# A change to a kernel

A Trainium2 kernel in raw Bass. Each change is traced through the code before it is run; then its result is given, and at the end why.

## The inputs

From the reference program:

~~~python
D_MODEL = 1024
BATCH = 1
SEQ = 512
DEPTH = 1
CHUNK = 64
D_MIX = D_MODEL
LRU_WIDTH = D_MIX // 4
LRU_HEADS = 4
LRU_HEAD_DIM = LRU_WIDTH // LRU_HEADS
CONV_WIDTH = 4
LRU_C = 8.0
FOX_WIDTH = D_MIX // 2
FOX_HEAD_DIM = 64
FOX_HEADS = FOX_WIDTH // FOX_HEAD_DIM
Q_BLOCK = 128
RWKV_WIDTH = D_MIX - LRU_WIDTH - FOX_WIDTH
RWKV_HEAD_DIM = 64
RWKV_HEADS = RWKV_WIDTH // RWKV_HEAD_DIM
DECAY_RANK = 32
AAA_RANK = 32
GATE_RANK = 64
N_GROUPS = 4
EXPERTS_PER_GROUP = 4
N_EXPERTS = N_GROUPS * EXPERTS_PER_GROUP
TOP_K = 2
D_EXPERT = 256
NORM_EPS = 1e-6
GN_EPS = 64e-5
LRU_COLS = 2 * LRU_WIDTH
FOX_COLS = 3 * FOX_WIDTH + FOX_HEADS
RWKV_COLS = 3 * RWKV_WIDTH + DECAY_RANK + AAA_RANK + GATE_RANK
D_IN = LRU_COLS + FOX_COLS + RWKV_COLS
DEPTH_2 = 2
CHUNK_2 = 128
RET_HEADS = 4
RET_QK_DIM = 128
RET_V_DIM = 256
RET_QK_WIDTH = RET_HEADS * RET_QK_DIM
RET_V_WIDTH = RET_HEADS * RET_V_DIM
GMLP_GROUPS = 4
GMLP_WIDTH = D_MODEL
GMLP_GROUP_DIM = GMLP_WIDTH // GMLP_GROUPS
def setup_inputs(seed=0):
    out = dict(first_inputs(seed))
    for name, value in second_inputs(seed + 1).items():
        if name != "x":
            out[name + "_2"] = value
    return out
def setup_inputs(seed=0):
    import zlib
    import numpy as np
    out = dict(_drawn_inputs(seed))
    spreads = {}
    factors = {'lru_ba': 8.0,
     'lru_bx': 8.0,
     'lru_norm_g': 3.165,
     'fox_qnorm_g': 3.039,
     'fox_knorm_g': 4.147,
     'fox_norm_g': 3.015,
     'rwkv_w2': 8.0,
     'rwkv_a0': 3.407,
     'rwkv_kk': 4.609,
     'rwkv_ka': 3.477,
     'rwkv_ln_g': 5.893,
     'rwkv_ln_b': 8.0,
     'norm2_g': 3.059,
     'router_gb': 3.899,
     'router_eb': 5.293,
     'b_ada_2': 3.19,
     'norm1_2': 8.0,
     'norm2_2': 6.185,
     'bs_gmlp_2': 4.513,
     'vnorm_gmlp_2': 28.388,
     'b_pool_2': 51.645,
     'pool_scale_2': 3.768,
     'final_norm_2': 7.975}
    for name, (base, spread) in spreads.items():
        noise = np.random.default_rng([zlib.crc32(name.encode()), seed]).standard_normal(out[name].shape)
        drawn = base * np.exp(spread * noise) if base else spread * noise
        out[name] = __import__('jax').numpy.asarray(drawn.astype(out[name].dtype))
    for name, factor in factors.items():
        out[name] = (out[name] * factor).astype(out[name].dtype)
    return out
~~~

## The kernel

This version passes the check below. Parts that the changes do not touch are left out, as marked.

~~~python
from contextlib import ExitStack, contextmanager
import concourse.bass as bass
import numpy as np
from concourse import mybir
F32 = mybir.dt.float32
F32R = mybir.dt.float32r
I32 = mybir.dt.int32
ALU = mybir.AluOpType
ACT = mybir.ActivationFunctionType
AX = mybir.AxisListType
P = 128
TOK = 512
TB = TOK // P
D = 1024
# ... lines 15 to 17 left out
EPS = 1e-6
GN_EPS = 64e-5
IN1_PAIRS, OUT1_PAIRS = 6, 2
GROUPS, PER_GROUP = 4, 4
# ... lines 22 to 25 left out
W_COLS = GROUPS * PER_GROUP + 1
# ... lines 27 to 35 left out
ADA_FIRST, ADA_SLOTS = 16, 3
# ... lines 37 to 40 left out
CH = 64
NCH = TOK // CH
HEADS = 4
# ... lines 44 to 48 left out
    out, at = {}, 0
# ... lines 50 to 53 left out
V1, V1_COLS = _places([
    ("norm1", 8), ("conv_w", 8), ("conv_b", 2), ("lru_ba", 2), ("lru_bx", 2), ("lru_lambda", 2),
    ("lru_norm", 2), ("fox_fb", 1), ("fox_qn", 1), ("fox_kn", 1), ("fox_norm", 4), ("mu", 7),
    ("w0", 2), ("a0", 2), ("kk", 2), ("ka", 2), ("rk", 2), ("ln_g", 2), ("ln_b", 2), ("norm2", 8),
    ("c", 8), ("inv_freq", 1), ("sign", 1), ("final", 8), ("router_b", 20), ("router_w", 160), ("decay_k", 4),
    ("inv_count", 64), ("ranks", 4), ("blk_end", 3), ("blk_no", 3), ("step", STAIRS), ("step4", STAIRS),
    ("step12", STAIRS), ("slot", TB)])
# ... lines 61 to 67 stand in the diff
def down_slab(x):
    return 3 * x + 4 if x < EXPERT_STEPS - 1 else MOE_SLABS - 1
# ... lines 70 to 98 left out
def build(nc, t):
    with ExitStack() as whole:
        def sb(name, shape, dt=F32, ctx=whole):
            return ctx.enter_context(nc.sbuf_tensor("sb_" + name, shape, dt))
# ... lines 103 to 108 left out
        h_hi = sb("h_hi", [P, KT, TOK], F32R)
        h_lo = sb("h_lo", [P, KT, TOK], F32R)
# ... lines 111 to 113 left out
        T = sb("T", [P, 4, TOK])
        ident = sb("ident", [P, P])
# ... lines 116 to 118 left out
        pd = [whole.enter_context(nc.psum_tensor(f"pd{i}", [P, TOK], F32)) for i in range(4)]
        px = [whole.enter_context(nc.psum_tensor(f"px{i}", [P, TOK], F32)) for i in range(4)]
# ... lines 121 to 123 left out
        slab_done = [sem(f"slab_done{j}") for j in range(2)]
        slab_out = [sem(f"slab_out{j}") for j in range(2)]
# ... lines 126 to 131 left out
        ada_used, c_row_loaded, c_row_ready = sem("ada_used"), sem("c_row_loaded"), sem("c_row_ready")
# ... lines 133 to 142 left out
        def v1(name, i=0, rows=slice(0, P)):
            return vec[rows, V1[name].start + i:V1[name].start + i + 1]
# ... lines 145 to 154 left out
        def remainder(pool, m, j):
            pool.wait_ge(w_hi_ready[j], m + 1)
            pool.tensor_tensor(w_lo[j][:], raw[j][:], w_hi[j][:].bitcast(F32),
                               ALU.subtract).then_inc(w_lo_ready[j], 1)
# ... lines 159 to 185 left out
        def slab_piece(pe, j, k, hi, lo, at=None):
            for f in range(2):
                cols = slice(k * SLAB_COLS + f * P, k * SLAB_COLS + f * P + P)
                out = pd[(2 * j if at is None else at) + f][:]
                pe.matmul(out, w_hi[j][:, cols], hi[:, k], start=(k == 0), stop=False)
                pe.matmul(out, w_hi[j][:, cols], lo[:, k], start=False, stop=False)
                last = pe.matmul(out, w_lo[j][:, cols], hi[:, k], start=False, stop=(k == KT - 1))
            if k == KT - 1:
                last.then_inc(slab_done[j], 1)
# ... lines 195 to 248 left out
        def norm_add(dve, u, sq, added, which=(1, 2)):
# ... lines 250 to 391 left out
        def norm_vector(dve, v, u, sq, gain, shift=None, m=None):
# ... lines 393 to 415 left out
        W = over("W", w_hi[0], 0, [P, 2 * KT, TOK])
        def ada_dot(dve, slot, rounds, tiles, row, into):
            dve.wait_ge(ada_loaded[slot], 16 * rounds + 16)
            dve.tensor_tensor_reduce(tiles[slot], tiles[slot], row, 1.0, 0.0, ALU.mult, ALU.add,
                                     into).then_inc(ada_used, 1)
        Y = sb("Y", [P, KT, TOK])
        stage = ExitStack()
        M = sb("M", [P, 36, TOK], ctx=stage)
        fl = sb("fl", [P, TOK], ctx=stage)
        c1 = sb("c1", [P, C1_COLS], ctx=stage)
        blk = sb("blk", [P, P], ctx=stage)
        small = sb("small", [P, 88], ctx=stage)
# ... lines 428 to 434 left out
        CT, YS = b_s, k_s
# ... lines 436 to 439 left out
        X, XT = (Y[:, n:n + 2].rearrange("p a (t n) -> p (a t) n", t=2) for n in (0, 4))
# ... lines 441 to 443 left out
        lru_x, lru_g, lb_sum = M[:, 0:2], M[:, 14:16], M[:, 30:32]
        gelu = lru_g
        xc, li, la = Y[:, 6:8], M[:, 18:20], M[:, 16:18]
        lr, lb = W[:, 2:4], W[:, 8:10]
        lh = lr
        lru_sqr = W[:, 4:6]
        ln_c, ln_v, ln_p = M[:, 32:34], M[:, 34:36], M[:, 10:12]
# ... lines 451 to 459 stand in the diff
        c_row_first = M[:, 18:20].rearrange("p a n -> p (a n)")
        def qz(h):
            return H[:, h]
        def kz(h):
            return xT[:, 4 + h // 2] if h % 2 == 0 else W[:, 12 + h // 2]
# ... lines 465 to 467 left out
        def cc(name):
            return c1[:, C1[name]]
# ... lines 470 to 476 left out
        def stage_sem(name):
            stage_sems.append(nc.alloc_semaphore(name=name))
            return stage_sems[-1]
        c_loaded = stage_sem("c_loaded")
        shifted, lora_in, lora_gate_in, lora_w, lora_a, lora_g = (stage_sem(n) for n in (
            "shifted", "lora_in", "lora_gate_in", "lora_w", "lora_a", "lora_g"))
        dec_out, gate_a, gate_g = stage_sem("dec_out"), stage_sem("gate_a"), stage_sem("gate_g")
        kk_raw, kk_sq, kk_sum, kk_root = stage_sem("kk_raw"), stage_sem("kk_sq"), stage_sem("kk_sum"), stage_sem("kk_root")
        bonus_in, bonus_sum, cum_ready, prev_ready = (stage_sem(n) for n in (
            "bonus_in", "bonus_sum", "cum_ready", "prev_ready"))
        decays, scaled = stage_sem("decays"), stage_sem("scaled")
        tr_done, tr_out = stage_sem("tr_done"), stage_sem("tr_out")
        gram_done, gram_out, x0_out, x0_ready = (stage_sem(n) for n in (
            "gram_done", "gram_out", "x0_out", "x0_ready"))
        ct_ready, ct_x, ct_x_out, x_ct_x, x_next = (stage_sem(n) for n in (
            "ct_ready", "ct_x", "ct_x_out", "x_ct_x", "x_next"))
        seq_w, seq_w_out, seq_u, seq_u_out, seq_s, seq_s_out, seq_o, seq_o_out = (stage_sem(n) for n in (
            "seq_w", "seq_w_out", "seq_u", "seq_u_out", "seq_s", "seq_s_out", "seq_o", "seq_o_out"))
        ln_mean, ln_cen, ln_sq, ln_var, ln_root, y_rwkv = (stage_sem(n) for n in (
            "ln_mean", "ln_cen", "ln_sq", "ln_var", "ln_root", "y_rwkv"))
        lru_xc, lru_gates, lru_acts, lru_sqrt_in, lru_b, lru_val, lru_sq, lru_sum, lru_root, y_lru = (
# ... lines 498 to 506 stand in the diff
            "fox_sq", "fox_root", "fox_scaled", "fox_turned", "y_fox", "fl_in"))
        qk_norm, sc_inv, o_out, o_late = (stage_sem(n) for n in ("qk_norm", "sc_inv", "o_out", "o_late"))
# ... lines 509 to 513 left out
        qz_zero, c_row_first_loaded, c_row_first_ready = (stage_sem(n) for n in (
            "qz_zero", "c_row_first_loaded", "c_row_first_ready"))
# ... lines 516 to 529 stand in the diff
        @block.sync
        def _(sp):
# ... lines 532 to 534 left out
            sp.dma_start(ident[:], t["ident"]).then_inc(vec_loaded, 16)
# ... lines 536 to 540 left out
            sp.dma_start(blk[:], t["blk"]).then_inc(c_loaded, 16)
# ... lines 542 to 544 left out
            def load_ada(first, count):
                for n in range(first, first + count):
                    if n < ADA_SLOTS:
                        sp.wait_ge(scaled, 2)
                    else:
                        sp.wait_ge(ada_used, n - ADA_SLOTS + 1)
                    sp.dma_start(ada_first[n % ADA_SLOTS], t["ada"][n]).then_inc(ada_first_loaded[n % ADA_SLOTS], 16)
# ... lines 552 to 555 left out
            load_ada(0, 3)
            load(4, 1)
# ... lines 558 to 582 stand in the diff
            pool.memset(H[64:65, 0:8:2], 1.0).then_inc(qz_ones, 1)
            pool.memset(H[0:64, 1:8:2], 0.0).then_inc(qz_zero, 1)
            pool.wait_ge(qz_zero, 2)
            pool.memset(H[0:1, 1:8:2], 1.0).then_inc(qz_ones, 1)
            pool.wait_ge(qz_ones, 2)
            remainder(pool, IN1_PAIRS, 0)
        @block.tensor
        def _(pe):
# ... lines 591 to 602 left out
            lora = cc("lora")
# ... lines 604 to 672 left out
            def first_product(n):
# ... lines 674 to 677 left out
                if n >= TB:
                    pe.wait_ge(x_next, n - TB + 1)
# ... lines 680 to 685 left out
            def second_products(n):
                b = n % TB
                pe.wait_ge(ct_x_out, n + 1)
                if n >= 2:
                    pe.wait_ge(x_next, n - 1)
                for h in range(HEADS):
# ... lines 692 to 740 stand in the diff
                pe.wait_ge(seq_s_out, c + 1)
# ... lines 742 to 786 left out
            def chunk_s(c):
# ... lines 788 to 790 left out
                for j in range(2):
                    last = pe.matmul(seq_so[:, j * P:(j + 1) * P], b_tok[rows, b, j * P:(j + 1) * P],
# ... lines 793 to 818 stand in the diff
            chunk_u(2)
# ... lines 820 to 842 stand in the diff
                for j in range(2):
                    pe.matmul((seq_wu, seq_so)[j][:], blk[:], OT[:, j], start=True, stop=True).then_inc(ln_mean, 1)
# ... lines 845 to 852 left out
            def lru_sums(j):
                pe.wait_ge(lru_sq, j + 1)
                for b in range(TB):
                    last = pe.matmul(seq_wu[:, b:b + 1], lru_sqr[:, j, b * P:(b + 1) * P], ones[:, 0:1],
                                     start=False, stop=(j == 1 and b == TB - 1), skip_group_check=True)
                if j == 1:
                    last.then_inc(lru_sum, 1)
# ... lines 860 to 875 left out
            def scores(n):
                h, qb = UNITS[n]
                if n >= 2:
                    pe.wait_ge(sc_exp, n - 1)
# ... lines 880 to 891 stand in the diff
                pe.matmul(out[:, keys - P:keys], ident[:], maskneg, start=False, stop=True).then_inc(sc_done, 1)
# ... lines 893 to 898 stand in the diff
                    last = pe.transpose(turn_bank[n % 2][:, b * P:(b + 1) * P], probs[:, n % 4, b * P:(b + 1) * P],
                                        ident[:])
# ... lines 901 to 915 left out
            for n in range(len(UNITS) + 3):
# ... lines 917 to 932 left out
                if n == 6:
# ... lines 934 to 941 stand in the diff
                    spread_ln(n - 25)
# ... lines 943 to 950 left out
        def _(act):
# ... lines 952 to 960 left out
            def store(m, j, dst):
                act.wait_ge(slab_done[j], m + 1)
# ... lines 963 to 968 left out
            act.wait_ge(slab_done[0], 1)
            act.copy(A[:, 6], pd[0][:])
            act.wait_ge(fl_in, 1)
            act.activation(fl[0:8], pd[1][0:8], ACT.Identity,
                           bias=v1("fox_fb", rows=slice(0, 8))).then_inc(slab_out[0], 1)
# ... lines 974 to 976 left out
            act.copy(T[32:64, 3], A[32:64, 6]).then_inc(lora_in, 1)
            act.activation(T[64:128, 3], A[64:128, 6], ACT.Sigmoid).then_inc(lora_gate_in, 1)
# ... lines 979 to 989 left out
            for j in range(2):
                act.wait_ge(kk_raw, j + 1)
                act.activation(T[:, j], kk[:, j], ACT.Square).then_inc(kk_sq, 1)
            for j in range(2):
# ... lines 994 to 998 left out
                act.activation(QR[:, j, 0], b_s[:, j], ACT.Exp, scale=LOG_DECAY).then_inc(decays, 1)
            store(1, 0, A[:, 0:2])
            split(act, 2, 0)
            for j in range(2):
                act.wait_ge(kk_sum, j + 1)
                act.activation(T[:, j], px[2 + j][:], ACT.Sqrt).then_inc(kk_root, 1)
# ... lines 1005 to 1018 left out
            def store_tokens(m, j):
                act.wait_ge(slab_done[j], m + 1)
# ... lines 1021 to 1024 left out
            def store_late(m, j, dst):
                act.wait_ge(slab_done[j], m + 1)
# ... lines 1027 to 1043 stand in the diff
                    act.wait_ge(x_ct_x, n - 1)
                act.copy(YS[:, n % 2, 0:HEADS * CH], pd[n % 2][:, 0:HEADS * CH]).then_inc(ct_x_out, 1)
# ... lines 1046 to 1051 left out
                if n == 1:
# ... lines 1053 to 1056 left out
                    a(act.activation(small[:, 20:22], small[:, 20:22], ACT.Ln, bias=1.0))
                    a(act.activation(small[:, 22:24], lam, ACT.Relu, scale=-1.0))
                    for j in range(2):
                        a(act.activation(soft[:, j:j + 1], small[:, 20 + j:21 + j], ACT.Identity,
# ... lines 1061 to 1093 stand in the diff
            def decay(j):
                act.wait_ge(lru_acts, 2)
                act.activation(la[:, j], lr[:, j], ACT.Exp, scale=small[:, 18 + j:19 + j])
                act.activation(lb[:, j], lr[:, j], ACT.Tanh, scale=small[:, 16 + j:17 + j]).then_inc(lru_b, 1)
            def chunk_out(c):
# ... lines 1099 to 1123 stand in the diff
                if n >= 4:
                    act.wait_ge(sc_pv, n - 3)
                act.copy(probsT[:, n % 4, 0:keys], turn_bank[n % 2][:, 0:keys]).then_inc(sc_tr_out, 1)
            def weighted_out(n):
                h, i = UNITS[n][0], n // 8
                if n < LATE:
                    act.wait_ge(sc_pv, n + 1)
                    act.wait_ge(sc_inv, n + 1)
                    act.activation(o_tok[i][:, h * CH:(h + 1) * CH], out_bank[n % 2][:, 0:CH], ACT.Copy,
                                   scale=small[:, 40 + n % 4:41 + n % 4]).then_inc(o_out, 1)
                if h == 7:
                    out_there(act, n)
                    act.activation(o_sq, o_tok[i], ACT.Square,
                                   accum_out=small[:, 44 + i:45 + i]).then_inc(fox_sq, 1)
            def block_roots(i, count):
                act.wait_ge(fox_sq, i + count)
                act.activation(small[:, 48 + i:48 + i + count], small[:, 44 + i:44 + i + count], ACT.Sqrt, bias=EPS,
                               scale=1.0 / 512).then_inc(fox_root, 1)
            for n in range(len(UNITS) + 4):
                if n < len(UNITS):
# ... lines 1144 to 1148 left out
                    act.activation(probs[:, n % 4, 0:keys], pd[n % 2][:, 0:keys], ACT.Exp,
                                   bias=small[:, 32 + n % 4:33 + n % 4],
                                   accum_out=small[:, 36 + n % 4:37 + n % 4]).then_inc(sc_exp, 1)
# ... lines 1152 to 1155 left out
                if n == len(UNITS) + 1:
                    act.preload_act_table(ACT.Sqrt)
                if n >= 4:
                    weighted_out(n - 4)
# ... lines 1160 to 1171 stand in the diff
                    block_roots(0, 2)
                    act.wait_ge(sums_out, 1)
                    act.activation(small[:, 64:68], small[:, 64:68], ACT.Sqrt, bias=EPS, scale=1.0 / 256)
                    act.activation(small[:, 68:84], small[:, 68:84], ACT.Sqrt, bias=GN_EPS,
                                   scale=1.0 / CH).then_inc(ln_root, 1)
# ... lines 1177 to 1181 left out
        def _(dve):
            v = steps["vector"] = Steps(dve, vector_steps)
            dve.wait_ge(vec_loaded, 48)
            def ada_begin(n):
                    dve.wait_ge(ada_first_loaded[n % ADA_SLOTS], 16 * (n // ADA_SLOTS) + 16)
                    tile = ada_first[n % ADA_SLOTS]
                    dve.tensor_tensor_reduce(tile, tile, c_row_first, 1.0, 0.0, ALU.mult, ALU.add,
                                             mod[:, n:n + 1]).then_inc(ada_used, 1)
# ... lines 1190 to 1210 left out
            for j in range(2):
                v(dve.tensor_scalar(kk[:, j], A[:, 2 + j], v1("kk", j), None, ALU.mult), kk_raw, j + 1)
            dve.wait_ge(gate_a, 2)
# ... lines 1214 to 1224 stand in the diff
                v(dve.reciprocal(T[:, j], T[:, j]))
                v(dve.tensor_tensor(kk[:, j], kk[:, j], T[:, j], ALU.mult))
# ... lines 1227 to 1232 stand in the diff
            for j in range(2):
                dve.wait_ge(decays, j + 1)
# ... lines 1235 to 1255 left out
                dve.tensor_tensor(tiles(X[:, b]), tiles(X[:, b]), four(cc("eye")), ALU.add)
                v(dve.tensor_tensor(tiles(XT[:, b]), tiles(XT[:, b]), four(cc("eye")), ALU.add), x0_ready, b + 1)
            levels = cc("levels")
            def mask(n):
                lv, b = n // TB, n % TB
                m = four(levels[:, lv * CH:(lv + 1) * CH])
                v(dve.tensor_tensor(tiles(CT[:, n % 2, 0:HEADS * CH]), G[:, 4 * b:4 * b + 4, 0:CH], m, ALU.mult),
                  ct_ready, n + 1)
            def update(n):
                b = n % TB
# ... lines 1266 to 1273 stand in the diff
                    return
                ins = dve.scalar_tensor_tensor(xc[:, j, s:TOK], lru_x[:, j, 0:TOK - s],
                                               v1("conv_w", 2 * (3 - s) + j), xc[:, j, s:TOK], ALU.mult, ALU.add)
                if s < 3:
                    v(ins)
                else:
                    v(ins, lru_xc, j + 1)
            mask(0)
            mask(1)
            for n in range(TB * INVERSE_LEVELS):
# ... lines 1284 to 1289 left out
                if n < ADA_FIRST:
                    ada_begin(n)
                if n == 3:
                    dve.wait_ge(fl_soft, 1)
# ... lines 1294 to 1299 stand in the diff
            dve.memset(S_old, 0.0)
            dve.memset(S_bd[1], 0.0)
            v(dve.memset(S_bd[0], 0.0), seq_s_out, 1)
            half = [slice(0, TOK // 2), slice(TOK // 2, TOK)]
            quarter = [slice(n * P, (n + 1) * P) for n in range(4)]
            def lb_one(j):
                dve.wait_ge(lru_b, j + 1)
                v(dve.tensor_scalar(lb_sum[:, j], lb[:, j], 1.0, None, ALU.add))
            def lb_over(j, u):
# ... lines 1309 to 1322 stand in the diff
            def lru_scale(j):
# ... lines 1324 to 1327 left out
            def lru_times(j):
                dve.wait_ge(lru_gelu, 2)
# ... lines 1330 to 1334 left out
            def chunk_u_out(c):
                rows = slice((c % 2) * CH, (c % 2 + 1) * CH)
                dve.wait_ge(seq_u, c + 1)
                if c:
                    dve.wait_ge(seq_o, c)
                v(dve.tensor_copy(U_sb[rows], seq_wu[rows, 256:512]), seq_u_out, c + 1)
                for j in range(2):
                    last = dve.tensor_scalar(S_old[:, j * P:(j + 1) * P], S_bd[c % 2][:, j * P:(j + 1) * P],
                                             d_end[:, j, c:c + 1], None, ALU.mult)
                v(last)
            def chunk_s_out(c):
                dve.wait_ge(seq_s, c + 1)
                for j in range(2):
                    for u in range(2):
                        head, cols = slice(64 * u, 64 * u + 64), slice(j * P + 64 * u, j * P + 64 * u + 64)
                        last = dve.scalar_tensor_tensor(S_bd[(c + 1) % 2][head, cols], seq_so[head, cols],
                                                        d_end[head, j, c:c + 1], S_old[head, cols],
# ... lines 1352 to 1387 stand in the diff
                  ln_cen, j + 1)
# ... lines 1389 to 1400 left out
            def block_out(i, bank):
                dve.wait_ge(fox_turned, i + 1)
                b = UNITS[8 * i][1]
                gain = vec[:, V1["fox_norm"]].unsqueeze(2).to_broadcast([P, 4, P])
                v(dve.tensor_tensor(Y[:, 2:6, b * P:(b + 1) * P], bank[:].rearrange("p (k n) -> p k n", k=4), gain,
                                    ALU.mult), y_fox, i + 1)
            def weighted_out(n):
                h, i = UNITS[n][0], n // 8
                dve.wait_ge(sc_pv, n + 1)
                dve.tensor_scalar(o_tok[i][:, h * CH:(h + 1) * CH], out_bank[n % 2][:, 0:CH],
                                  small[:, 40 + n % 4:41 + n % 4], None, ALU.mult).then_inc(o_late, 1)
            for n in range(len(UNITS) + 4):
                c = BESIDE + n
                if n < len(UNITS):
                    keys = (UNITS[n][1] + 1) * P
                    dve.wait_ge(sc_done, n + 1)
                    if n >= 4:
# ... lines 1418 to 1424 stand in the diff
                    chunk_w_out(c)
                if n >= LATE + 4:
                    weighted_out(n - 4)
                if 1 <= n <= len(UNITS):
# ... lines 1429 to 1432 left out
                    v(dve.reciprocal(small[:, 40 + p % 4:41 + p % 4], small[:, 36 + p % 4:37 + p % 4]), sc_inv, p + 1)
# ... lines 1434 to 1460 stand in the diff
                    block_inverses(0, 2)
                    dve.wait_ge(ln_root, 1)
                    v(dve.reciprocal(small[:, 64:84], small[:, 64:84]), sums_out, 2)
# ... lines 1464 to 1485 left out
        V, QK, MG = (sb(n, [P, KT, TOK]) for n in ("V", "QK", "MG"))
# ... lines 1487 to 2328 left out
        def _(dve):
# ... lines 2330 to 2508 left out
            for l in range(LAYERS):
# ... lines 2510 to 2575 left out
                def branch_product(at, i, part=None):
# ... lines 2577 to 2583 left out
                    if part is not None:
                        ins.then_inc(branch_part, 1)
                        dve.wait_ge(branch_part, 8 * l + part + 1)
                        for f in range(2):
                            to = MG[:, bass.ds(2 * i + f, 1)]
# ... lines 2589 to 2618 left out
                for k in range(KT):
# ... lines 2620 to 2622 left out
                    bias = b_sgu[:, (k // 2) * P:(k // 2 + 1) * P].unsqueeze(1).to_broadcast([P, TB, P])
# ... lines 2624 to 2674 left out
                def up_down(q, last_group=False):
# ... lines 2676 to 2680 left out
                    dve.wait_ge(ada_used, ADA_FIRST + ADA_COLS * l + ADA_RING * (ADA_EARLY + 1) + ADA_RING * q)
# ... lines 2682 to 2707 left out
def constants():
# ... lines 2709 to 2711 left out
    before, upto, eye = (a.astype(np.float32) for a in (cs < cq, cs <= cq, cs == cq))
    level = []
    for n in range(INVERSE_LEVELS + 1):
        m = 1 << n
        level.append(((cq // (2 * m) == cs // (2 * m)) & (cq // m % 2 == 1) & (cs // m % 2 == 0)).astype(np.float32))
# ... lines 2717 to 2724 stand in the diff
    rel = pos[None, :] - pos[:, None]
    dec = [np.where(rel >= 0, np.exp(log_gamma[h] * np.maximum(rel, 0)), 0).astype(f) for h in range(HEADS)]
    dec_q = [np.broadcast_to(np.exp(log_gamma[h] * (pos + 1)).astype(f), (P, P)) for h in range(HEADS)]
    dec_k = np.exp(log_gamma[None, :] * (P - 1 - pos[:, None])).astype(f)
# ... lines 2729 to 2783 left out
    for name, src in (("norm1", "norm1_g"), ("conv_w", "conv_w"), ("conv_b", "conv_b"), ("lru_ba", "lru_ba"),
                      ("lru_bx", "lru_bx"), ("lru_lambda", "lru_lambda"), ("lru_norm", "lru_norm_g"),
                      ("fox_norm", "fox_norm_g"), ("mu", "rwkv_mu"), ("w0", "rwkv_w0"), ("a0", "rwkv_a0"),
                      ("kk", "rwkv_kk"), ("ka", "rwkv_ka"), ("rk", "rwkv_rk"), ("ln_g", "rwkv_ln_g"),
                      ("ln_b", "rwkv_ln_b"), ("norm2", "norm2_g"), ("c", "c_2"), ("final", "final_norm_2")):
# ... lines 2789 to 2816 left out
        for name, src in (("norm1", "norm1_2"), ("norm2", "norm2_2"), ("vnorm", "vnorm_gmlp_2"),
                          ("b_pool", "b_pool_2"), ("pool_scale", "pool_scale_2")):
# ... lines 2819 to 2842 left out
~~~

## The check

Each version is built for the chip and then run in the instruction-level simulator with its race detector on. The run must end, and the outputs must be finite and agree with the reference within bounds. A version can fail by a data race, a semaphore race, a deadlock, NaN or inf, wrong values, a read of memory that it has not written, or a refusal by the build. The simulator fills memory that was never written with NaN and refuses most reads of bytes that still belong to an earlier tile. The race detector takes semaphore waits and drains, with what follows from them, as order. Queue order serves between TensorE's matmuls and transposes, except in the row-tile case below; on another engine it does not order a compute instruction's write after an earlier compute instruction's read, whatever the distance. It also counts as data races, when nothing orders them, two engines on one PSUM bank and 32-partition quadrant, reads included; two matmuls from different row tiles of one tiling mode into one bank and quadrant; and two Pool instructions in which different Q7 cores both read or both write the same 16 partitions, the cores being counted from each operand's start partition. A wait on an engine's compute instruction covers its earlier compute instructions. Most reads of SBUF or PSUM bytes last written under another tensor's name are refused, padding included.

## Change 1, to the kernel above

~~~diff
--- before.py
+++ after.py
@@ -61,7 +61,7 @@
 V2, V2_COLS = _places([("norm1", 8), ("norm2", 8), ("vnorm", 8), ("b_pool", 8), ("pool_scale", 8)])
 C1, C1_COLS = _places([
     ("gram", 256), ("x0", 64), ("x0t", 64), ("levels", 320), ("eye", 64), ("causal", 128),
-    ("lora", 256), ("lru_wa", 256), ("lru_wx", 256), ("halves", 32)])
+    ("lora", 256), ("lru_wa", 256), ("lru_wx", 256)])
 INVERSE_LEVELS = 5
 def gate_slab(x, part):
     return x * 3 - 1 + part if x else part
@@ -451,9 +451,7 @@
         q_raw = T[:, 0:4]
         v_att, k_att = xT[:, 0:4], xT[:, 4:8]
         o_tok, o_sq = [M[:, n] for n in (0, 1, 8, 9)], T[:, 2]
-        sq_qk = [M[:, 12 + n] for n in range(8)]
-        qk_rstd = M[0:16, 12]
-        spread = W[0:16, 10:12].rearrange("p a n -> p (a n)")
+        qk_square, qk_rstd = Y[:, 2:4], Y[:, 6:8]
         fl_a, fl_b = M[0:8, 0], M[0:8, 1]
         probs, probsT = H[:, 12:16], M[:, 4:8]
         ada_first = [M[:, 12 + 2 * n:14 + 2 * n].rearrange("p a n -> p (a n)") for n in range(ADA_SLOTS)]
@@ -498,9 +496,9 @@
             stage_sem(n) for n in ("lru_xc", "lru_gates", "lru_acts", "lru_sqrt_in", "lru_b", "lru_val",
                              "lru_sq", "lru_sum", "lru_root", "y_lru"))
         lru_gelu = stage_sem("lru_gelu")
-        qk_inv, qk_spread = stage_sem("qk_inv"), stage_sem("qk_spread")
-        qk_sq, qk_sum, qk_root, qk_ready, fl_soft, negc_ready = (stage_sem(n) for n in (
-            "qk_sq", "qk_sum", "qk_root", "qk_ready", "fl_soft", "negc_ready"))
+        qk_log, qk_scale = stage_sem("qk_log"), stage_sem("qk_scale")
+        qk_sq, qk_sum, qk_ready, fl_soft, negc_ready = (stage_sem(n) for n in (
+            "qk_sq", "qk_sum", "qk_ready", "fl_soft", "negc_ready"))
         sc_done, sc_max, sc_exp, sc_tr, sc_tr_out, sc_pv = (stage_sem(n) for n in (
             "sc_done", "sc_max", "sc_exp", "sc_tr", "sc_tr_out", "sc_pv"))
         fox_sq, fox_root, fox_scaled, fox_turned, y_fox, fl_in = (stage_sem(n) for n in (
@@ -516,14 +514,14 @@
         ada_first_loaded = [stage_sem(f"ada_first_loaded{n}") for n in range(ADA_SLOTS)]
         sums_out, lru_spread, ln_spread = (stage_sem(n) for n in ("sums_out", "lru_spread", "ln_spread"))
         gate_row = [stage_sem(f"gate_row{n}") for n in range(4)]
-        qz_ones, spread_ready = stage_sem("qz_ones"), stage_sem("spread_ready")
+        qz_ones = stage_sem("qz_ones")
         LAST_LEVEL = TB * (INVERSE_LEVELS - 1)
         UNITS = [(h, qb) for qb in (3, 2, 1, 0) for h in range(8)]
         BESIDE = 4
         LATE = 16
-        SPREADS = (0, 4, 1, 5, 2, 6, 3, 7)
-        turn_bank, spread_bank, out_bank = (px[1], pd[3]), (px[3], pd[0]), (px[3], pd[2])
-        gate_bank = (pd[1], px[1])
+        QK_AT = (3, 5, 7, 9, 11, 13, 16, 18)
+        turn_bank, sum_bank, out_bank = (px[1], pd[3]), (px[2], px[3]), (px[3], pd[2])
+        gate_bank = (px[1], px[3], pd[2], pd[3])
         seq_wu, seq_so = px[0], px[2]
         mixers = ExitStack()
         block = mixers.enter_context(nc.Block())
@@ -558,25 +556,23 @@
             load(5, 0)
             load_ada(3, 2)
             load(5, 1)
-            load_ada(5, 5)
+            load_ada(5, 8)
             load(IN1_PAIRS, 0)
-            load_ada(10, 4)
+            load_ada(13, 3)
             load(IN1_PAIRS, 1)
-            load_ada(14, 2)
             sp.wait_ge(negc_ready, 1)
             for n in range(4):
-                sp.wait_ge(qk_ready, 2 * n + 2)
+                sp.wait_ge(qk_ready, n + 1)
                 for h in (2 * n, 2 * n + 1):
                     sp.dma_start(kz(h)[spare_row(h)], fl[h:h + 1]).then_inc(gate_row[n], 16)
         @block.gpsimd
         def _(pool):
             pool.memset(fl[:], 0.0).then_inc(fl_in, 1)
-            with pool.Fori(0, IN1_PAIRS) as m:
+            for m, j in ((0, 0), (0, 1), (1, 0)):
+                remainder(pool, m, j)
+            with pool.Fori(3, IN1_PAIRS) as m:
                 for j in range(2):
                     remainder(pool, m, j)
-            pool.wait_ge(slab_done[0], IN1_PAIRS)
-            pool.tensor_copy(spread.rearrange("p (h n) -> p h n", n=CH),
-                             ident[0:16, 0:16].unsqueeze(2).to_broadcast([16, 16, CH])).then_inc(spread_ready, 1)
             pool.wait_ge(slab_done[1], IN1_PAIRS)
             pool.memset(H[64:128, 0:8:2], 0.0).then_inc(qz_zero, 1)
             pool.wait_ge(qz_zero, 1)
@@ -692,49 +688,40 @@
                     s = head_cols(h)
                     for u in range(2) if n < LAST_LEVEL else ():
                         r = chunk_rows(u)
-                        pe.matmul(px[2 * (n % 2)][r, s], XT[r, b, s], YS[r, n % 2, s], start=True, stop=True)
+                        pe.matmul(px[n % 2][r, s], XT[r, b, s], YS[r, n % 2, s], start=True, stop=True)
                     for u in range(2):
                         r = chunk_rows(u)
-                        last = pe.matmul(px[2 * (n % 2) + 1][r, s], YS[r, n % 2, s], XT[r, b, s],
-                                         start=True, stop=True)
+                        last = pe.matmul(px[n % 2][r, HEADS * CH + h * CH:HEADS * CH + (h + 1) * CH],
+                                         YS[r, n % 2, s], XT[r, b, s], start=True, stop=True)
                 last.then_inc(x_ct_x, 1)
             def late_pieces(first, count):
                 for p in range(first, first + count):
                     m, j, k = 4 + p // 16, p // 8 % 2, p % 8
                     if k == 0:
-                        pe.wait_ge(slab_out[1 - j], m + j)
+                        if p < 24:
+                            pe.wait_ge(slab_out[1 - j], m + j)
                         slab_starts(pe, m, j)
-                    slab_piece(pe, j, k, h_hi, h_lo, at=2)
+                    slab_piece(pe, j, k, h_hi, h_lo, at=2 if p < 24 else 0)
             def filled(n):
                 return 24 * n // (TB * INVERSE_LEVELS)
+            def qk_sums(p):
+                pe.wait_ge(qk_sq, p + 1)
+                if p >= 2:
+                    pe.wait_ge(qk_log, p - 1)
+                pe.matmul(sum_bank[p % 2][:], blk[:], qk_square[:, p % 2], start=True, stop=True).then_inc(qk_sum, 1)
             first_product(0)
             for n in range(TB * INVERSE_LEVELS):
                 if n + 1 < TB * INVERSE_LEVELS:
                     first_product(n + 1)
                 second_products(n)
                 late_pieces(filled(n), filled(n + 1) - filled(n))
-            halves = cc("halves")
-            def qk_sums(n):
-                i = (n + 4) % 8
-                pe.wait_ge(qk_sq, n + 1)
-                pe.matmul(pd[0][0:16], halves[:, 16 - 2 * i:32 - 2 * i], sq_qk[n], start=(n == 0),
-                          stop=(n == 7)).then_inc(qk_sum, 1)
+                if n in QK_AT:
+                    qk_sums(QK_AT.index(n))
             def lru_gate(n):
                 name, j = ("lru_wa", "lru_wx")[n // 2], n % 2
                 pe.wait_ge(lru_xc, j + 1)
-                if n >= 2:
-                    pe.wait_ge(lru_acts, n - 1)
-                pe.matmul(gate_bank[n % 2][:], cc(name)[:, j * P:(j + 1) * P], xc[:, j],
+                pe.matmul(gate_bank[n][:], cc(name)[:, j * P:(j + 1) * P], xc[:, j],
                           start=True, stop=True).then_inc(lru_gates, 1)
-            def qk_spreads(p):
-                n = SPREADS[p]
-                if p == 0:
-                    pe.wait_ge(spread_ready, 1)
-                    pe.wait_ge(qk_inv, 4)
-                if p >= 2:
-                    pe.wait_ge(qk_norm, p - 1)
-                pe.matmul(spread_bank[p % 2][:], spread[:, n * P:(n + 1) * P], qk_rstd,
-                          start=True, stop=True).then_inc(qk_spread, 1)
             def chunk_w(c):
                 b, u = c // 2, c % 2
                 rows, toks = slice(u * CH, (u + 1) * CH), slice(c * CH, (c + 1) * CH)
@@ -793,26 +780,23 @@
                                      U_sb[rows, j * P:(j + 1) * P], start=False, stop=(j == 1),
                                      skip_group_check=True)
                 last.then_inc(seq_s, 1)
-            for n in range(4):
-                qk_sums(n)
             pe.wait_ge(x_next, TB * INVERSE_LEVELS)
+            pe.wait_ge(qk_log, 8)
             chunk_w(0)
-            qk_sums(4)
-            qk_sums(5)
+            late_pieces(24, 1)
             chunk_u(0)
             chunk_known(0)
-            qk_sums(6)
-            qk_sums(7)
+            late_pieces(25, 1)
             chunk_s(0)
-            late_pieces(24, 2)
+            late_pieces(26, 1)
             chunk_w(1)
             chunk_o(0)
-            late_pieces(26, 1)
+            late_pieces(27, 1)
             chunk_u(1)
             chunk_known(1)
-            late_pieces(27, 1)
+            late_pieces(28, 1)
             chunk_s(1)
-            late_pieces(28, 2)
+            late_pieces(29, 1)
             chunk_w(2)
             chunk_o(1)
             late_pieces(30, 1)
@@ -820,23 +804,16 @@
             chunk_known(2)
             late_pieces(31, 1)
             chunk_s(2)
-            qk_spreads(0)
-            qk_spreads(1)
+            pe.wait_ge(slab_out[0], IN1_PAIRS)
+            lru_gate(0)
             chunk_w(3)
             chunk_o(2)
-            qk_spreads(2)
-            lru_gate(0)
+            lru_gate(1)
             chunk_u(3)
             chunk_known(3)
-            qk_spreads(3)
-            lru_gate(1)
+            lru_gate(2)
             chunk_s(3)
-            qk_spreads(4)
-            lru_gate(2)
-            qk_spreads(5)
             lru_gate(3)
-            qk_spreads(6)
-            qk_spreads(7)
             def seq_means():
                 pe.wait_ge(seq_s_out, NCH + 1)
                 pe.wait_ge(seq_o_out, NCH)
@@ -880,12 +857,11 @@
                 keys = (qb + 1) * P
                 out = pd[n % 2]
                 if n == 0:
-                    pe.wait_ge(qz_ones, 2)
-                if n == 0:
-                    pe.wait_ge(qk_norm, 8)
-                    pe.wait_ge(lru_acts, 4)
+                    pe.wait_ge(slab_out[1], IN1_PAIRS)
+                if n < 2:
+                    pe.wait_ge(qz_ones, n + 1)
                 if n < 8:
-                    pe.wait_ge(qk_ready, 2 * (h // 2) + 2)
+                    pe.wait_ge(qk_ready, h // 2 + 1)
                     pe.wait_ge(gate_row[h // 2], 32)
                 pe.matmul(out[:, 0:keys], qz(h)[:, qb * P:(qb + 1) * P], kz(h)[:, 0:keys],
                           start=True, stop=False)
@@ -893,6 +869,8 @@
             def turn(n):
                 h, qb = UNITS[n]
                 pe.wait_ge(sc_exp, n + 1)
+                if n == 0:
+                    pe.wait_ge(lru_acts, 4)
                 if n >= 2:
                     pe.wait_ge(sc_tr_out, n - 1)
                 for b in range(qb + 1):
@@ -934,8 +912,8 @@
                     seq_means()
                 if n in (11, 12):
                     ln_sums(n - 11)
-                if n in (13, 14):
-                    lru_sums(n - 13)
+                if n in (15, 16):
+                    lru_sums(n - 15)
                 if n == 24:
                     spread_lru()
                 if n in (25, 26):
@@ -1027,17 +1005,31 @@
                 for f in range(2):
                     last = act.copy(dst[:, f], pd[2 + f][:])
                 last.then_inc(slab_out[j], 1)
+            def store_gelu(m, j, dst):
+                act.wait_ge(slab_done[j], m + 1)
+                for f in range(2):
+                    act.activation(dst[:, f], pd[f][:], ACT.Gelu_apprx_tanh).then_inc(lru_gelu, 1)
+                act.wait_ge(lru_gelu, 2)
+                act.sem_inc(slab_out[j], 1)
             store_tokens(3, 0)
             split_next(act, 3, 1)
             store_tokens(3, 1)
             split_next(act, 4, 0)
             act.wait_ge(scaled, 2)
-            def squares(n):
-                if n < 4:
-                    src = k_att[:, n]
-                else:
-                    src = q_raw[:, n - 4]
-                act.activation(sq_qk[n], src, ACT.Square).then_inc(qk_sq, 1)
+            def qk_tile(p):
+                return k_att[:, p] if p < 4 else q_raw[:, p - 4]
+            def squares(p):
+                if p >= 2:
+                    act.wait_ge(qk_sum, p - 1)
+                act.activation(qk_square[:, p % 2], qk_tile(p), ACT.Square).then_inc(qk_sq, 1)
+            def inverse_root(p):
+                act.wait_ge(qk_sum, p + 1)
+                if p >= 2:
+                    act.wait_ge(qk_norm, p - 1)
+                act.activation(qk_rstd[:, p % 2], sum_bank[p % 2][:], ACT.Ln, bias=EPS,
+                               scale=1.0 / 64).then_inc(qk_log, 1)
+                act.wait_ge(qk_log, p + 1)
+                act.activation(qk_rstd[:, p % 2], qk_rstd[:, p % 2], ACT.Exp, scale=-0.5).then_inc(qk_scale, 1)
             for n in range(TB * INVERSE_LEVELS):
                 act.wait_ge(ct_x, n + 1)
                 if n >= 2:
@@ -1061,33 +1053,27 @@
                                          bias=small[:, 22 + j:23 + j]))
                     a(act.mul(small[:, 16:18], small[:, 16:18], 8.0))
                     a(act.mul(small[:, 18:20], small[:, 16:18], -1.0))
+                if n - 1 in QK_AT:
+                    inverse_root(QK_AT.index(n - 1))
                 if n == 7:
                     store_late(4, 0, q_raw[:, 0:2])
                     split(act, 5, 0)
                 if n == 14:
                     store_late(4, 1, q_raw[:, 2:4])
                     split(act, 5, 1)
-                if n >= 17:
-                    if n == 17:
-                        act.wait_ge(ada_used, ADA_FIRST)
-                        act.wait_ge(slab_out[0], IN1_PAIRS - 1)
-                        act.wait_ge(slab_out[1], IN1_PAIRS - 1)
-                    for i in range(3 * n - 51, min(3 * n - 48, 8)):
-                        squares(i)
+                if n + 1 in QK_AT:
+                    squares(QK_AT.index(n + 1))
             act.wait_ge(negc_ready, 1)
             store_late(5, 0, lru_x)
             def gate(n):
                 dst, bias = ((lr, "lru_ba"), (li, "lru_bx"))[n // 2]
                 act.wait_ge(lru_gates, n + 1)
-                act.activation(dst[:, n % 2], gate_bank[n % 2][:], ACT.Sigmoid, bias=v1(bias, n % 2)).then_inc(lru_acts, 1)
-            def per_head(p):
-                n = SPREADS[p]
-                act.wait_ge(qk_norm, p + 1)
-                if n < 4:
-                    act.copy(qz(2 * n)[0:64], q_raw[0:64, n])
-                    act.copy(qz(2 * n + 1)[64:128], q_raw[64:128, n]).then_inc(qk_ready, 1)
-                else:
-                    act.copy(kz(2 * n - 7), k_att[:, n - 4]).then_inc(qk_ready, 1)
+                act.activation(dst[:, n % 2], gate_bank[n][:], ACT.Sigmoid, bias=v1(bias, n % 2)).then_inc(lru_acts, 1)
+            def heads(n):
+                act.wait_ge(qk_norm, 5 + n)
+                act.copy(qz(2 * n)[0:64], q_raw[0:64, n])
+                act.copy(qz(2 * n + 1)[64:128], q_raw[64:128, n])
+                act.copy(kz(2 * n + 1), k_att[:, n]).then_inc(qk_ready, 1)
             def lb_root(j):
                 act.wait_ge(lru_sqrt_in, j + 1)
                 act.activation(lb[:, j], lb[:, j], ACT.Sqrt, scale=2.0).then_inc(lru_b, 1)
@@ -1099,25 +1085,14 @@
                 act.wait_ge(seq_o, c + 1)
                 act.copy(OT[:, :, c * CH:(c + 1) * CH], seq_so[:, 0:2 * CH].rearrange(
                     "p (a b) -> p a b", a=2)).then_inc(seq_o_out, 1)
-            act.preload_act_table(ACT.Sqrt)
-            act.wait_ge(qk_sum, 8)
-            act.activation(qk_rstd, pd[0][0:16], ACT.Sqrt, bias=EPS, scale=1.0 / 64).then_inc(qk_root, 1)
             chunk_out(0)
             chunk_out(1)
-            store_late(5, 1, lru_g)
-            per_head(0)
-            per_head(1)
+            store_gelu(5, 1, lru_g)
+            heads(0)
             chunk_out(2)
             for n in range(4):
-                per_head(2 + n)
                 gate(n)
-            per_head(6)
-            per_head(7)
-            decay(0)
-            decay(1)
-            act.wait_ge(slab_out[1], IN1_PAIRS)
-            for j in range(2):
-                act.activation(gelu[:, j], lru_g[:, j], ACT.Gelu_apprx_tanh).then_inc(lru_gelu, 1)
+            heads(1)
             def copy_turned(n):
                 keys = (UNITS[n][1] + 1) * P
                 act.wait_ge(sc_tr, n + 1)
@@ -1160,12 +1135,16 @@
                 if n in (8, 9):
                     act.wait_ge(ln_cen, n - 7)
                     act.activation(ln_v[:, n - 8], ln_c[:, n - 8], ACT.Square).then_inc(ln_sq, 1)
-                if n == 5:
+                if n in (0, 1):
+                    heads(2 + n)
+                if n in (2, 3):
+                    decay(n - 2)
+                if n == 7:
                     lb_root(0)
                     lb_root(1)
                     act.preload_act_table(ACT.Exp)
-                if n in (10, 12):
-                    j = (n - 10) // 2
+                if n in (12, 14):
+                    j = (n - 12) // 2
                     act.wait_ge(lru_val, j + 1)
                     act.activation(lru_sqr[:, j], lh[:, j], ACT.Square).then_inc(lru_sq, 1)
                 if n == 21:
@@ -1214,11 +1193,13 @@
             for j in range(2):
                 v(dve.tensor_scalar(T[:, 2], B_a[:, j], v1("ka", j), small[:, 24 + j:25 + j], ALU.mult, ALU.add))
                 v(dve.tensor_tensor(A[:, 2 + j], A[:, 2 + j], T[:, 2], ALU.mult))
+            remainder(dve, 1, 1)
             dve.wait_ge(slab_out[0], 2)
             shift((0, 1), 4)
             for j in range(2):
                 v(dve.scalar_tensor_tensor(bonus[:, j], A[:, j], v1("rk", j), A[:, 2 + j], ALU.mult, ALU.mult),
                   bonus_in, j + 1)
+            remainder(dve, 2, 0)
             for j in range(2):
                 dve.wait_ge(kk_root, j + 1)
                 v(dve.tensor_scalar(T[:, j], T[:, j], 1e-12, None, ALU.max))
@@ -1227,6 +1208,7 @@
                 v(dve.tensor_tensor(B_a[:, j], B_a[:, j], kk[:, j], ALU.mult))
             dve.wait_ge(slab_out[1], 2)
             shift((4, 5), 6)
+            remainder(dve, 2, 1)
             for j in range(2):
                 dve.wait_ge(bonus_sum, j + 1)
                 v(dve.tensor_tensor(bonus[:, j], px[j][:], A[:, 4 + j], ALU.mult))
@@ -1266,8 +1248,13 @@
                 dve.wait_ge(x_ct_x, n + 1)
                 s = slice(0, HEADS * CH)
                 if n < LAST_LEVEL:
-                    dve.tensor_tensor(X[:, b], X[:, b], px[2 * (n % 2)][:, s], ALU.subtract)
-                v(dve.tensor_tensor(XT[:, b], XT[:, b], px[2 * (n % 2) + 1][:, s], ALU.subtract), x_next, n + 1)
+                    dve.tensor_tensor(X[:, b], X[:, b], px[n % 2][:, s], ALU.subtract)
+                v(dve.tensor_tensor(XT[:, b], XT[:, b], px[n % 2][:, HEADS * CH:2 * HEADS * CH], ALU.subtract),
+                  x_next, n + 1)
+            def normalise(p):
+                dve.wait_ge(qk_scale, p + 1)
+                to, gain = (k_att[:, p], v1("fox_kn")) if p < 4 else (q_raw[:, p - 4], small[:, 30:31])
+                v(dve.scalar_tensor_tensor(to, to, gain, qk_rstd[:, p % 2], ALU.mult, ALU.mult), qk_norm, p + 1)
             def conv(j, s):
                 if s == 0:
                     v(dve.tensor_scalar(xc[:, j], lru_x[:, j], v1("conv_w", 6 + j), v1("conv_b", j), ALU.mult, ALU.add))
@@ -1294,6 +1281,9 @@
                     v(dve.tensor_tensor(fl_a, fl_a, fl_b, ALU.add))
                     v(dve.memset(fl_b, 1.0))
                     v(dve.tensor_tensor_scan(fl[0:8], fl_b, fl_a, 0.0, ALU.mult, ALU.add), negc_ready, 1)
+                if n - 2 in QK_AT:
+                    normalise(QK_AT.index(n - 2))
+            normalise(7)
             dve.wait_ge(ada_used, ADA_FIRST)
             dve.memset(W_sb, 0.0)
             dve.memset(U_sb, 0.0)
@@ -1309,14 +1299,6 @@
                 v(dve.reciprocal(lb_sum[:, j, half[u]], lb_sum[:, j, half[u]]))
             def lb_product(j):
                 v(dve.tensor_tensor(lb[:, j], lb[:, j], lb_sum[:, j], ALU.mult), lru_sqrt_in, j + 1)
-            def qk_inverse(u):
-                dve.wait_ge(qk_root, 1)
-                dve.reciprocal(qk_rstd[:, quarter[u]], qk_rstd[:, quarter[u]]).then_inc(qk_inv, 1)
-            def normalise(p):
-                n = SPREADS[p]
-                dve.wait_ge(qk_spread, p + 1)
-                to, gain = (q_raw[:, n], small[:, 30:31]) if n < 4 else (k_att[:, n - 4], v1("fox_kn"))
-                v(dve.scalar_tensor_tensor(to, to, gain, spread_bank[p % 2][:], ALU.mult, ALU.mult), qk_norm, p + 1)
             def lru_input(j):
                 dve.wait_ge(lru_acts, 3 + j)
                 v(dve.tensor_tensor(li[:, j], li[:, j], xc[:, j], ALU.mult))
@@ -1352,36 +1334,26 @@
                                                         ALU.mult, ALU.add)
                 v(last, seq_s_out, c + 2)
             chunk_w_out(0)
-            chunk_u_out(0)
             dve.wait_ge(slab_out[0], IN1_PAIRS)
             conv(0, 0)
+            chunk_u_out(0)
             conv(0, 1)
             chunk_s_out(0)
-            qk_inverse(0)
+            conv(0, 2)
             chunk_w_out(1)
-            qk_inverse(1)
-            conv(0, 2)
+            conv(0, 3)
             chunk_u_out(1)
-            qk_inverse(2)
-            conv(0, 3)
+            conv(1, 0)
             chunk_s_out(1)
-            qk_inverse(3)
+            conv(1, 1)
             chunk_w_out(2)
-            conv(1, 0)
-            conv(1, 1)
+            conv(1, 2)
             chunk_u_out(2)
-            conv(1, 2)
             conv(1, 3)
             chunk_s_out(2)
-            normalise(0)
-            normalise(1)
             chunk_w_out(3)
-            normalise(2)
             chunk_u_out(3)
-            normalise(3)
             chunk_s_out(3)
-            for p in range(4, 8):
-                normalise(p)
             def ln_centre(j):
                 dve.wait_ge(ln_mean, j + 1)
                 v(dve.scalar_tensor_tensor(ln_c[:, j], (seq_wu, seq_so)[j][:], -1.0 / CH, OT[:, j], ALU.mult, ALU.add),
@@ -1418,7 +1390,7 @@
                         dve.wait_ge(sc_exp, n - 3)
                     v(dve.tensor_reduce(small[:, 32 + n % 4:33 + n % 4], pd[n % 2][:, 0:keys], AX.X, ALU.max,
                                         negate=True), sc_max, n + 1)
-                if n == 5:
+                if n == 7:
                     lb_product(0)
                     lb_product(1)
                 if c < NCH:
@@ -1434,27 +1406,27 @@
                 if c < NCH:
                     chunk_u_out(c)
                     chunk_s_out(c)
-                if n in (1, 2):
-                    lb_one(n - 1)
-                if 1 <= n < 5:
-                    lb_over((n - 1) // 2, (n - 1) % 2)
+                if n in (3, 4):
+                    lb_one(n - 3)
+                if 3 <= n < 7:
+                    lb_over((n - 3) // 2, (n - 3) % 2)
                 if n in (5, 6):
                     lru_input(n - 5)
                 if n in (6, 7):
                     ln_centre(n - 6)
                 if n in (12, 13):
                     ln_scaled(n - 12)
-                if n == 8:
+                if n == 10:
                     lru_scale(0)
                     lru_scan(0)
-                if n == 9:
+                if n == 11:
                     lru_times(0)
                     lru_scale(1)
-                if n == 10:
+                if n == 12:
                     lru_scan(1)
-                if n == 11:
+                if n == 13:
                     lru_times(1)
-                if n == 15:
+                if n == 17:
                     dve.wait_ge(lru_sum, 1)
                     v(dve.tensor_copy(small[:, 64:84], seq_wu[:, 0:20]), sums_out, 1)
                 if n == 22:
@@ -2717,8 +2689,7 @@
     twice = lambda *parts: np.tile(np.concatenate(parts, 1), (P // CH, 1))
     c1 = {
         "gram": twice(before, -upto, before, upto), "x0": twice(-level[0].T), "x0t": twice(-level[0]),
-        "levels": twice(*level[1:]), "eye": twice(eye), "causal": np.where(q <= s, 0.0, -1e30).astype(np.float32),
-        "halves": (np.arange(32)[None, :] == 16 + s // CH).astype(np.float32)}
+        "levels": twice(*level[1:]), "eye": twice(eye), "causal": np.where(q <= s, 0.0, -1e30).astype(np.float32)}
     f = np.float32
     log_gamma = np.log1p(-np.power(f(2.0), f(-5.0) - np.arange(HEADS, dtype=f)).astype(f)).astype(f)
     pos = np.arange(P, dtype=f)
~~~

### Trace

1. Hunks in order.
- C1 loses "halves". `sq_qk`, `spread` and the old `qk_rstd` go; `qk_square, qk_rstd = Y[:, 2:4], Y[:, 6:8]`.
- Semaphores: `qk_log`, `qk_scale` are new; `qk_inv`, `qk_spread`, `qk_root`, `spread_ready` go. `sum_bank` is px[2]/px[3]; `gate_bank` has four banks; `QK_AT` is new.
- SP: ada loads are regrouped, and `qk_ready` counts 1 to 4. Pool: remainders 1/1, 2/0, 2/1 move to DVE; `spread` goes.
- PE: products share px[n % 2]; late pieces 24 to 31 go to pd[0]/pd[1]; sums enter the loop; gates, scores, turn and lru_sums change.
- ACT: `store_gelu`, `squares`, `inverse_root`, `heads`; decay and roots move. DVE: `normalise` enters the loop, conv moves, the LRU steps except `lru_input` come two units later.

2. Ada loads. 3+2+8+3 = 16, as `ADA_FIRST` needs. Load 12 waits `ada_used` >= 10, then load(6,0), then 13 to 15. ACT issues split(5,0) at n=7, and its slab (4,0) finishes in PE's n=6 trip (filled(7)=8), so no cycle is seen through ada 13. The body of `load` is left out.

3. Remainders. `w_lo_ready[1]` counts Pool 1, DVE 2 and 3, Pool 4. Can Pool's 4 overtake DVE's 3? It waits `w_hi_ready[1]` >= 4, whose split follows slab (2,1), and that slab needs `w_lo_ready[1]` = 3. For j=0, Pool's 4 likewise follows DVE's 3. DVE's (2,0) needs split(2,0), printed right after `store(1, 0, ...)` and before `kk_root`. For (1,1), the split and PE's order against the lora products are left out. The subtraction has two SBUF inputs of equal start partitions, legal on VectorE.

4. Shared product bank. X uses columns 0:256 and XT 256:512 of px[n % 2]. Row tile u=0 writes partitions 0:64 and u=1 writes 64:128, so the row tiles never share a bank and quadrant. Each matmul is start and stop, so a `first_mm` that clears bits, as the Trainium skill's PSUM page describes, harms no open sum. PE at n waits `x_next` >= n-1, the update of n-2 on the same bank.

5. Sum pipeline, p=0: squares at ACT n=2, sum at PE n=3, root at ACT n=4, normalise at DVE n=5. p=2: squares at n=6 waits `qk_sum` >= 1; PE n=7 waits `qk_log` >= 1, set at ACT n=4; ACT n=8 waits `qk_norm` >= 1, set at DVE n=5. p=5 is at 12/13/14/15. p=7: squares n=17, sum n=18, root n=19, and DVE n=20 does not exist, so the explicit `normalise(7)` serves it. PE reaches the sum after first_product(n+1), so ACT at n+1 can get there. No cycle. Ln to Exp in place has `act.wait_ge(qk_log, p + 1)`.

6. New Y bytes. X is Y[:,0:2], XT is Y[:,4:6], hence disjoint. `xc` is Y[:,6:8], first written by conv after normalise(7) on the same DVE, whose `v` steps order it. Other aliases of Y[:,2:4] would stand in left-out lines.

7. Are q tiles stored before they are squared? The ACT wait on `slab_out` is removed. squares(4) runs at n=10; PE's piece 8 in trip 7 waits `slab_out[0]` >= 5, and ct_x 10 onward carries that. squares(6) runs at n=15 after `store_late(4, 1, ...)` at n=14. PE waits `slab_out[1]` >= 5 at piece 16, late in trip 14, while ct_x 16 comes from first_product(15), earlier in that trip. So ct_x 16 does not carry the store. Between the store and the read lie split(5,1), a YS copy and several waits on one in-order engine. The check's text denies queue order to a write after a read; this is a read after a write at a distance. The body of `split` is left out. This is not shown to be a race, but stays the weakest access. squares(7) at n=17 is covered by ct_x 17.

8. k tiles at n=2: they are not stored by the m=3 token stores, and their own store line is left out; if it is m=2, PE's later slabs on the same banks carry it through `slab_done`.

9. Bank handover. chunk_w(0) waits `x_next` 20 and `qk_log` 8, freeing px[0] to px[3]. Pieces 24 to 31 (m=5, j=1) write pd[0]/pd[1], last read by the YS copies, for which second_products waited `ct_x_out` 20. pd[2]/pd[3] are freed by `slab_out[0]` >= 6 before lru_gate(0); the four gates have distinct banks. scores(0) waits `slab_out[1]` >= 6, raised after `lru_gelu` 2, so pd[0]/pd[1] are read out. turn(0) waits `lru_acts` 4 before px[1] and pd[3], and the out banks are used only after it.

10. Chunk phase order. ACT does store_late(5,0), chunk_out 0 and 1, then store_gelu. PE issues chunk_o(1) before pieces 30 and 31, so ACT is not needed earlier than it comes. lru_gate(0) needs conv(0,3), which DVE does before chunk_u_out(1); gate(1) needs conv(1,3), before chunk_s_out(2). No cycle closes.

11. Dropped `ada_used` wait on ACT. store_gelu writes M[:,14:16], an ada slot. ACT has waited `seq_o` 2, which needs DVE's state memsets and W outputs, issued after `dve.wait_ge(ada_used, ADA_FIRST)`. gate(2) and gate(3) write M[:,18:20], the old c row, behind `lru_xc` and the same wait. Both close.

12. heads(n) waits `qk_norm` >= 5+n, covering k tile n and q tile n. Odd kz goes to W; even kz is k_att itself. The spare-row DMA into k_att waits `qk_ready` >= n+1, raised by the copy that reads it. heads(2), heads(3) run at ACT n=0, 1, before scores(4) and scores(6) need them. `qz_ones` >= n+1 matches even, then odd heads.

13. LRU delays. decay at ACT n=2, 3; lb_one at DVE n=3, 4; lb_over (0,0),(0,1),(1,0),(1,1) at 3 to 6; product and root at 7; scale and scan at 10 to 12; squares at 12, 14; sums at 15, 16; the copy at 17. Each follows its producer. Removed semaphores have no remaining wait in the printed lines.

14. Weighing: no certain fault is printed. The riskiest new access is squares(6) reading q_raw[:, 2], ordered in the printed lines only by ACT's queue with several instructions between; if that does not count, it would be a data race. Next is DVE's remainder (1,1) as a possible hang in unseen lines. The bank handovers close on `pe.wait_ge(qk_log, 8)` and the `slab_out` waits. The forecast is a pass, with a moderate reserve for a race.

Verdict before the run: it passes the check (chance of passing: 66 in 100).

### Result

The version failed with a data race.

~~~text
RaceCondition: Single-core race (core 0)
READ(sb_T) without proper synchronization with prior op WRITE(sb_T) which is Activation instruction #116, but this READ is only synchronized with Activation instructions through #114.
Prior Instruction I-2590 : ACT TensorCopy wait:S[slab_done1]>=5 out=[dt.float32@sb_T_set+1024:[[2048, 128], [1, 512]]] in=[dt.float32@pd2_set:[[512, 128], [1, 512]]] 
Current Instruction I-2599 : ACT Activation wait:S[qk_sum]>=5 out=[dt.float32@sb_Y_set+1024:[[4096, 128], [1, 512]]] in=[dt.float32@sb_T_set+1024:[[2048, 128], [1, 512]], 0, 1, 0] func=ActivationFunctionType.Square  update:S[qk_sq]++1
~~~

## Trying a fix

Step 7 found it: the read is `squares(6)` (`qk_sum` >= 5) of `q_raw[:, 2]`; the prior write is the first copy of `store_late(4, 1, ...)` (`slab_done1` >= 5). The removed wait must return for this tile; `squares(4)` and `squares(7)` are already carried.

~~~diff
--- before.py
+++ after.py
@@ -1020,4 +1020,6 @@
                 return k_att[:, p] if p < 4 else q_raw[:, p - 4]
             def squares(p):
+                if p == 6:
+                    act.wait_ge(slab_out[1], IN1_PAIRS - 1)
                 if p >= 2:
                     act.wait_ge(qk_sum, p - 1)
~~~

`slab_out[1]` reaches 5 with the last copy of `store_late(4, 1, ...)`, and that covers the earlier copy into `q_raw[:, 2]`. The store stands at n=14 and the wait at n=15, so no deadlock arises; the sixth increment follows the wait on ACT. The bank handovers and LRU delays after the loop were hidden until now; in the printed lines they close, so a pass is likelier than not. Chance of passing: 77 in 100.

The patched version passed the check.

The run confirms the cause and that nothing hidden behind it fails the check; the patched version was not run on a chip. The patch cures the fault, giving up only ACT's freedom to start that square before the store has completed. "The removed wait must return" is too strong: 17 for 16 in `QK_AT` would put `squares(6)` at n=16, where `ct_x` >= 17 carries the store. That was not run.

## Why change 1 failed

The check's text takes semaphore waits and drains, with what follows from them, as order, and grants queue order between TensorE's matmuls and transposes, except in the row-tile case. A later ACT read of an earlier ACT write therefore needs a semaphore path or a drain. Before the change, `act.wait_ge(slab_out[1], IN1_PAIRS - 1)` under `if n == 17` gave that path ahead of all the squares.

On a chip the harm is unclear, not run. The Trainium skill's VectorE page reports stale same-engine reads without a semaphore, but one intervening DVE op removed them; here ACT has instructions between, and ScalarE is measured only for an accumulator result.

The trace in hindsight. Step 7 reached the exact pair and showed that "ct_x 16 does not carry the store". It then wrote "This is not shown to be a race", because several instructions lie between on "one in-order engine", and step 14 wrote "no certain fault is printed" and forecast a pass. Both quoted judgements are false in this check.

The sentence about a write after an earlier read was taken as if it left room for a read after a write at a distance; it does not. The printed code showed the need where nothing lies between: `inverse_root` has `act.wait_ge(qk_log, p + 1)` between two neighbouring ACT instructions.

Step 7's count of trips, piece 8 in trip 7, piece 16 in trip 14 and the squares at n=10, 15 and 17, holds. The possible hang at `remainder(dve, 1, 1)` in step 14 is no fault here: the patched version keeps that line and passes.

To carry over. When a change moves a consumer earlier and deletes its wait on a producer of the same ACT queue, find a semaphore path or a drain that carries that store; if the trace shows none, count it as a race in this check, however many instructions lie between.
